# A change to a kernel

A Trainium2 kernel in raw Bass. Each change is traced through the code before it is run; then its result is given, and at the end why.

## The inputs

From the reference program:

~~~python
D_MODEL = 1024
BATCH = 1
SEQ = 512
DEPTH = 1
HEAD_DIM = 64
N_Q_HEADS = D_MODEL // HEAD_DIM
N_KV_HEADS = N_Q_HEADS // 4
D_CONV = D_MODEL
CONV_WIDTH = 3
WINDOW = 128
BLOCK = 128
D_FF = ((8 * D_MODEL // 3 + 127) // 128) * 128
EPS = 1e-6
SPLITS = [D_CONV, D_CONV, D_CONV,
          N_Q_HEADS * HEAD_DIM, N_KV_HEADS * HEAD_DIM, N_KV_HEADS * HEAD_DIM,
          D_MODEL, D_MODEL]
D_IN = sum(SPLITS)
kernel_name = "hybrid_gated_conv_swa_encoder_block"
_drawn_inputs = setup_inputs
def setup_inputs(seed: int = 0) -> dict:
    key = jax.random.key(seed)
    ks = jax.random.split(key, 16)
    nrm = jax.random.normal
    f32 = jnp.float32
    L, D = DEPTH, D_MODEL
    return {
        "x": nrm(ks[0], (BATCH, SEQ, D), f32),
        "c": nrm(ks[1], (BATCH, D), f32),
        "w_ada": nrm(ks[2], (L, D, 6 * D), f32) * (0.5 * D ** -0.5),
        "b_ada": nrm(ks[3], (L, 6 * D), f32) * 0.01,
        "norm1_gain": 1.0 + 0.02 * nrm(ks[4], (L, D), f32),
        "w_in": nrm(ks[5], (L, D, D_IN), f32) * D ** -0.5,
        "conv_w": nrm(ks[6], (L, CONV_WIDTH, D_CONV), f32) * CONV_WIDTH ** -0.5,
        "q_gain": 1.0 + 0.02 * nrm(ks[7], (L, HEAD_DIM), f32),
        "k_gain": 1.0 + 0.02 * nrm(ks[8], (L, HEAD_DIM), f32),
        "sink": 0.5 * nrm(ks[9], (L, N_Q_HEADS), f32),
        "w_o": nrm(ks[10], (L, D, D), f32) * D ** -0.5,
        "norm2_gain": 1.0 + 0.02 * nrm(ks[11], (L, D), f32),
        "w_up": nrm(ks[12], (L, D, 2 * D_FF), f32) * D ** -0.5,
        "ffn_conv_w": nrm(ks[13], (L, CONV_WIDTH, D_FF), f32) * CONV_WIDTH ** -0.5,
        "ffn_conv_b": 0.01 * nrm(ks[14], (L, D_FF), f32),
        "w_down": nrm(ks[15], (L, D_FF, D), f32) * D_FF ** -0.5,
    }
def setup_inputs(seed=0):
    import zlib
    import numpy as np
    out = dict(_drawn_inputs(seed))
    spreads = {}
    factors = {'b_ada': 4.606,
     'norm1_gain': 7.692,
     'q_gain': 200.0,
     'k_gain': 200.0,
     'sink': 8.0,
     'norm2_gain': 64.0,
     'ffn_conv_b': 200.0}
    for name, (base, spread) in spreads.items():
        noise = np.random.default_rng([zlib.crc32(name.encode()), seed]).standard_normal(out[name].shape)
        drawn = base * np.exp(spread * noise) if base else spread * noise
        out[name] = __import__('jax').numpy.asarray(drawn.astype(out[name].dtype))
    for name, factor in factors.items():
        out[name] = (out[name] * factor).astype(out[name].dtype)
    return out
~~~

## The kernel

This version passes the check below. Parts that the changes do not touch are left out, as marked.

~~~python
import concourse.bass as bass
from concourse import mybir
from contextlib import ExitStack
import numpy as np
class Tally:
    def __init__(self, eng, sem):
        self.eng, self.sem, self.n, self.turn = eng, sem, 0, 0
    def enter(self, i, per):
        self.start, self.per, self.turn = self.n, per, i * per
    def leave(self, turns):
        assert self.n - self.start == self.per, (self.n - self.start, self.per)
        self.n, self.turn = self.start + turns * self.per, 0
    def inc(self, ins):
        ins.then_inc(self.sem, 1)
        self.n += 1
    def link(self, ins):
        self.inc(ins)
        self.eng.wait_ge(self.sem, self.turn + self.n)
def encoder_block(nc, x, c, w_ada, b_ada, norm1_gain, w_in, conv_w, q_gain, k_gain, sink, w_o,
# ... lines 20 to 22 left out
    MUL, ADD, SUB, MAX = ALU.mult, ALU.add, ALU.subtract, ALU.max
    P = 128
    S, D = x.shape[1], x.shape[2]
    KT = D // P
    NB = S // P
    HD = q_gain.shape[1]
    H = D // HD
    KV = H // 4
    HG = H // KV
# ... lines 32 to 34 left out
    EPS = 1e-6
    BAND = 3 * P
    MASKED = -1e35
    GELU_C, GELU_S = 0.044715, float(np.sqrt(2 / np.pi))
    RS = 1.0 / np.sqrt(HD)
    COL_B, COL_C, COL_U, COL_Q = 0, D, 2 * D, 3 * D
    COL_K = 4 * D
    COL_V = COL_K + KV * HD
    COL_GA = COL_V + KV * HD
    COL_GB = COL_GA + D
    NM = 6
    P_MIX = 0
    P_WO = P_MIX + NM * KV
    P_UP = P_WO + D // PC
    P_DOWN = P_UP + 2 * (FF // PC)
    CH = [8, 8, FT - 16]
    P_END = P_DOWN + len(CH) * (D // PC)
# ... lines 52 to 63 left out
    with ctx:
        def sb(name, shape, dt=fp32, into=ctx):
            return into.enter_context(nc.sbuf_tensor(name, shape, dt))
# ... lines 67 to 70 left out
        x_nat = sb("x_nat", [P, NB, D], into=start)
# ... lines 72 to 81 left out
        bias = sb("bias", [P, HG, BAND], into=mixer)
# ... lines 83 to 85 left out
        ada = sb("ada", [P, 2, D], into=mixer)
        acc = sb("acc", [P, D], into=mixer)
# ... lines 88 to 99 left out
        h_hi = sb("h_hi", [P, KT, S], f32r)
        h_lo = sb("h_lo", [P, KT, S], f32r)
        xT = sb("xT", [P, KT, S])
# ... lines 103 to 106 left out
        mod = sb("mod", [P, 6 * KT])
        amp = sb("amp", [P, 2, KT])
        c_act = sb("c_act", [P, 2, KT])
        ident = sb("ident", [P, P])
        ones = sb("ones", [P, P])
        sink_b = sb("sink_b", [P, H])
        ndist = sb("ndist", [P, BAND])
        st = sb("st", [P, 8, 16])
        sm = sb("sm", [P, 7, NB, HG])
        a_buf = sb("a_buf", [P, 2, S])
# ... lines 117 to 120 left out
        hT = x_nat[:, :, :].rearrange("p b d -> p (b d)").rearrange("p (k n) -> p k n", n=S)
# ... lines 122 to 126 left out
        bank = [ctx.enter_context(nc.psum_tensor(f"bank{i}", [P, S], fp32)) for i in range(8)]
        SC, TB, OB, MB = (2, 3), (4, 5), 6, 7
# ... lines 129 to 136 left out
        const_done = sem("const_done")
# ... lines 138 to 144 left out
        x_sq = sem("x_squared")
        x_rstd, xd_done, xr_done = sem("x_rstd"), sem("x_diag"), sem("x_rstd_spread")
        r_copy, xr_pool = sem("x_rstd_copied"), sem("x_normed_by_pool")
        ada_begun0 = sem("first_product")
        kvq_in = [sem(f"kvq_loaded{k}") for k in range(4)]
        kv_h, kv_l, q0_h, q0_l = sem("kv_high"), sem("kv_low"), sem("q_weights_high"), sem("q_weights_low")
        amp_half = sem("amp_half")
        kq_done, kn_half = sem("k_gains"), sem("k_normed_once")
        kv_done, kv_sq, red_done, amp_done = sem("kv_done"), sem("k_squared"), sem("mod_reduced"), sem("amp_done")
        xt_done, xt_out = sem("x_transposed"), sem("xt_copied")
# ... lines 155 to 157 left out
        h_f, h_h, h_ready = sem("h_float"), sem("h_high"), sem("h_ready")
        var_ready, root_ready = sem("var_ready"), sem("root_ready")
# ... lines 160 to 169 left out
        m_hi_pool = sem("merged_high_by_pool")
        m_hi, m_lo, m_lo_dve = sem("merged_high"), sem("merged_low"), sem("merged_low_last")
        x2_done, x2_sq, sum_done, ss_done, diag_done, r_done = (sem("x2"), sem("x2_squared"), sem("x2_summed"),
                                                                sem("norm2_sums"), sem("diag"), sem("rstd_spread"))
        wo_half, x2_half, sq_half, sum_half = (sem("wo_half"), sem("x2_half"), sem("x2_half_squared"),
                                               sem("x2_half_summed"))
        t2_done, h2_h, h2_f = sem("h2_scaled"), sem("h2_high"), sem("h2_float")
        h2_ready, h2_ready_pool = sem("h2_ready"), sem("h2_ready_by_pool")
        a_free, b_free = sem("act_drained_ffn"), sem("dve_drained_ffn")
        conv_done, f_sq, z_done, f_th = sem("ffn_conv"), sem("ffn_squared"), sem("gelu_arg"), sem("gelu_tanh")
        ffn_tiles = sem("ffn_tiles")
        yt_done = sem("y_transposed")
        act_done, dve_done, pool_done = sem("act_steps"), sem("dve_steps"), sem("pool_steps")
# ... lines 183 to 188 stand in the diff
            return bank[OB if (n, u) == (P_MIX + 1, 0) else u][:, :]
        def v_heads(b):
            return bank[2 + b][:, PC:2 * PC].rearrange("p (j d) -> p j d", d=HD)
        def slot_of(n):
            return n % 2 if n < P_UP else 2 if n == P_UP else (n + 1) % 2
        def raw(n):
            return third_raw[:, :, :] if slot_of(n) == 2 else w_raw[:, slot_of(n), :, :]
        def hi_of(n, u):
            return third_hi[:, u, :, :] if slot_of(n) == 2 else w_hi[:, slot_of(n), u, :, :]
        def lo_of(n, u):
            return third_lo[:, u, :, :] if slot_of(n) == 2 else w_lo[:, slot_of(n), u, :, :]
        def in_slot(n):
# ... lines 201 to 203 left out
        def wo_parts(k):
            if k < HT:
                return k_st[:, 0, k, :], k_st[:, 1, k, :]
            return h_hi[:, k, :], h_lo[:, k, :]
# ... lines 208 to 213 left out
        def tb(f):
            return (a_buf, b_buf)[f % 4 // 2][:, f % 2, :]
# ... lines 216 to 248 left out
        def _(sp):
# ... lines 250 to 272 left out
            for b in range(NB):
                sp.dma_start(x_nat[:, b, :], x[0, b * P:(b + 1) * P, :]).then_inc(x_in[b], 16)
# ... lines 275 to 280 left out
            def ada_tiles(i):
                by_tile = w_ada[0, :, 0:2 * D].rearrange("(k p) (s n) -> p k s n", p=P, s=2)
# ... lines 283 to 299 left out
            def ada_load(c, k):
# ... lines 301 to 310 left out
                sp.dma_start(ada[:, k % 2, :],
                             w_ada[0, k * P:(k + 1) * P, (c + 2) * D:(c + 3) * D]).then_inc(ada_in[k % 2], 16)
# ... lines 313 to 322 left out
            for n in range(D // PC):
# ... lines 324 to 339 left out
        def _(pool):
            steps = Tally(pool, pool_done)
# ... lines 342 to 346 left out
            def low_by_halves(n, u):
                pool.wait_ge(hi_ready, 2 * n + u + 1)
                for k in (slice(0, HT), slice(HT, KT)):
                    ins = pool.tensor_tensor(lo_of(n, u)[:, k, :], raw(n)[:, k, u * P:(u + 1) * P],
                                             hi_of(n, u)[:, k, :], SUB)
                ins.then_inc(lo_ready, 1)
            steps.link(pool.memset(ident[:, :], 0.0))
            pool.affine_select(out=ident[:, :], in_=ident[:, :], compare_op=ALU.not_equal, fill=1.0, base=0,
                               pattern=[[-1, P]], channel_multiplier=1).then_inc(const_done, 1)
            pool.memset(ones[:, :], 1.0).then_inc(const_done, 1)
            pool.iota(ndist[:, :], pattern=[[-1, BAND]], base=P, channel_multiplier=1,
                      allow_small_or_imprecise_dtypes=True).then_inc(const_done, 1)
            pool.wait_ge(dist_done, 1)
            steps.link(pool.affine_select(out=ndist[:, :], in_=ndist[:, :], compare_op=ALU.is_ge, fill=MASKED,
                                          base=2 * P, pattern=[[-1, BAND]], channel_multiplier=1))
            steps.link(pool.affine_select(out=ndist[:, :], in_=ndist[:, :], compare_op=ALU.is_ge, fill=MASKED,
                                          base=0, pattern=[[1, BAND]], channel_multiplier=-1))
            def start_low(t):
                pool.wait_ge(kv_h, t + 1)
                pool.tensor_tensor(kv_lo[:, t, :], kv_raw[t % 4], kv_hi[:, t, :], SUB).then_inc(kv_l, 1)
                pool.wait_ge(*((q0_h, t + 1) if t < KT - 1 else (hi_ready, 2)))
# ... lines 368 to 378 stand in the diff
            for h in range(HG):
                slope = float(np.float32(2.0 ** (-8.0 * (h + 1) / H)))
                pool.tensor_scalar(bias[:, h, :], ndist[:, :], slope, 1.0, MUL, MUL).then_inc(bias_done, 1)
            pool.wait_ge(kn_half, 1)
            for u in range(2):
                low_by_halves(P_MIX + 2, u)
            for g in range(KV):
                for i in range(2 * len(kinds(g))):
                    if pair_of(g, i // 2) + 2 <= P_WO:
                        low_by_halves(pair_of(g, i // 2) + 2, i % 2)
                    if i == 8 and g < KV - 1:
                        pool.wait_ge(score_free, (g + 1) * NB * HG + 2)
                        pool.tensor_scalar(bias[:, :, :], bias[:, :, :], 2.0 ** (-8 * HG // H), 1.0,
# ... lines 392 to 408 left out
            for f in range(1, KT, 2):
                pool.wait_ge(h2_f, f // 2 + 1)
                pool.tensor_tensor(h_lo[:, f, half(0)], tb(f)[:, half(0)], h_hi[:, f, half(0)],
# ... lines 412 to 418 left out
        def _(act):
            steps = Tally(act, act_done)
            def high(i, per, n, units=(0, 1)):
# ... lines 422 to 429 left out
                for u in units:
                    act.activation(hi_of(n, u), raw(n)[:, :, u * P:(u + 1) * P],
                                   ACT.Copy).then_inc(hi_ready, 1)
            act.wait_ge(c_t, 1)
            act.activation(c_act[:, 1, :], bank[5][:, 0:KT], ACT.Tanh, scale=0.5).then_inc(c_th, 1)
            def table_of_roots():
                act.activation(st[:, 5, 15:16], ones[:, 0:1], ACT.Sqrt)
            act.wait_ge(const_done, 2)
            table_of_roots()
            for b in range(NB):
                act.wait_ge(x_in[b], 16)
                act.activation(h_hi[:, 2 * b:2 * b + 2, :].rearrange("p k n -> p (k n)"), x_nat[:, b, :], ACT.Square,
                               accum_out=st[:, 0, b:b + 1]).then_inc(x_sq, 1)
            roots = 0
            def root(i, per, n, cols, src, dst):
                act.wait_ge(var_ready, at(i, per, n + 1))
# ... lines 446 to 465 stand in the diff
                if i:
# ... lines 467 to 494 stand in the diff
                    first_product(t // 2 + 2)
            def unit(n, u):
                act.wait_ge(units_done, 2 * n + u + 1)
            def query(q, u):
                unit(pair_of(q - 1, 4) if q else 0, u)
                if q:
                    act.wait_ge(s_done, q * NB * HG)
                for o in range(2):
                    r = slice(o * HD, (o + 1) * HD)
                    act.activation(q_st[r, 2 * u + o, :], bank[u][r, :], ACT.Copy).then_inc(q_hi, 1)
                if q == 1:
                    act.wait_ge(ssq_done, 2)
# ... lines 507 to 514 left out
            root(None, 0, 1, NB * KV, 1, 2)
# ... lines 516 to 518 left out
            act.activation(a_buf[:, 0, :], unit_bank(pair_of(0, 0), 0), ACT.Copy).then_inc(g_act, 1)
            for b in range(NB):
                act.wait_ge(kn_ready, b + 1)
                act.activation(v_st[:, b, :, 0, :], v_heads(b), ACT.Copy).then_inc(v_high, 1)
            def key_high(j):
                act.wait_ge(kt_done, j + 1)
                act.activation(k_st[:, 0, j, :], bank[OB + j % 2][:, :], ACT.Identity,
                               scale=c_act[:, 1, 0:1]).then_inc(kh_done, 1)
            for g in range(KV):
                def conv_c(u):
                    unit(pair_of(g, 0), u)
                    act.wait_ge(mix_free, g * 2 + 1 + u)
                    act.activation(a_buf[:, u, :], unit_bank(pair_of(g, 0), u), ACT.Copy).then_inc(g_act, 1)
                def exps(b):
                    w = BAND if 0 < b < NB - 1 else 2 * P
                    act.wait_ge(shift_ready, g * NB + (b + 1))
                    for h in range(HG):
                        act.activation(prob[:, b % 2, h, 0:w], prob[:, b % 2, h, 0:w], ACT.Exp,
                                       bias=sm[:, 1, b, h:h + 1], accum_out=sm[:, 3, b, h:h + 1]).then_inc(exp_done, 1)
                    act.activation(sm[:, 4, b, :], sm[:, 2, b, :], ACT.Exp).then_inc(exp_done, 1)
                def normalise(b):
                    w = P * len(TS[b])
                    act.wait_ge(n_ready, g * NB + (b + 1))
                    for h in range(HG):
                        act.activation(prob[:, b % 2, h, 0:w], prob[:, b % 2, h, 0:w], ACT.Identity,
                                       scale=sm[:, 5, b, h:h + 1]).then_inc(p_ready, 1)
                def turned_high(ts):
                    for t in ts:
                        act.wait_ge(t_done, g * NT + (t + 1))
                        act.activation(pt_hi[:, t % 2, :], bank[TB[t % 2]][:, :], ACT.Copy).then_inc(pt_h, 1)
                def heads_low(b):
# ... lines 550 to 552 left out
                    for o in range(2):
                        act.activation(y_buf[o * HD:(o + 1) * HD, :, b * P:(b + 1) * P],
                                       bank[OB][HD:P, :].rearrange("p (u o q) -> p u o q", u=2, o=2)[:, :, o, :],
                                       ACT.Copy).then_inc(out_low, 1)
                def gate(kind, u):
# ... lines 558 to 562 left out
                    act.activation(b_buf[:, u, :], bank[u][:, :], ACT.Tanh, scale=0.5).then_inc(g_act, 1)
                for slot in range(slots(g) + 1):
# ... lines 565 to 567 left out
                    if g == 0 and slot == Q0_NORM:
                        root(None, 0, 2, NB * HG, 1, 2)
# ... lines 570 to 591 left out
                    if g < KV - 1 and slot == Q_TURN[1]:
                        root(None, 0, 3 + g, NB * HG, 1, 2)
# ... lines 594 to 596 left out
            for k in range(HT, KT):
                act.wait_ge(mix_free, k + 3)
                act.activation(h_hi[:, k, :], merged[:, k, :], ACT.Copy).then_inc(m_hi, 1)
            table_of_roots()
            for n in range(D // PC):
                high(None, 0, P_WO + n + (2 if n == D // PC - 1 else 1))
                if n == D // PC - 2:
                    high(None, 0, P_UP)
                for f in (2 * n, 2 * n + 1):
# ... lines 606 to 613 left out
                    act.activation(b_buf[:, f % 2, :], xT[:, f, :],
                                   ACT.Square).then_inc(a_free if f in (2, 3) else x2_sq, 1)
            def square_half(i):
                c, f, _ = WO_HALVES[i]
                act.wait_ge(x2_half, i + 1)
                act.wait_ge(sum_done, f - 2)
                act.activation(b_buf[:, f % 2, half(c)], xT[:, f, half(c)], ACT.Square).then_inc(sq_half, 1)
            def h2_high(m):
                c, f = m // KT, m % KT
                act.wait_ge(t2_done, m + 1)
                act.activation(h_hi[:, f, half(c)], tb(f)[:, half(c)], ACT.Identity,
                               bias=mod[:, 3 * KT + f:3 * KT + f + 1]).then_inc(h2_h, 1)
                if by_pool(m):
                    act.activation(tb(f)[:, half(c)], tb(f)[:, half(c)], ACT.Identity,
                                   bias=mod[:, 3 * KT + f:3 * KT + f + 1]).then_inc(h2_f, 1)
            square_half(0)
            square_half(1)
            root(None, 0, 2 + KV, 2, 1, 2)
            square_half(2)
            for m in range(2 * KT):
# ... lines 634 to 636 left out
                if m == 4:
                    root(None, 0, 3 + KV, 2, 1, 2)
            with act.Fori(0, FF // PC) as j:
                U = 2 * P_UP
                for u in range(2):
                    act.wait_ge(units_done, j * 4 + (U + u + 1))
                    act.activation(pad[u][:, 1:S + 1], bank[2 + u][:, :], ACT.Copy).then_inc(a_free, 1)
                high(j, 2, P_UP + 2)
                for u in range(2):
                    act.wait_ge(conv_done, j * 2 + (u + 1))
                    act.activation(b_buf[:, u, :], a_buf[:, u, :], ACT.Square).then_inc(f_sq, 1)
                for u in range(2):
                    act.wait_ge(z_done, j * 2 + (u + 1))
                    act.activation(b_buf[:, u, :], b_buf[:, u, :], ACT.Tanh,
                                   scale=GELU_C * GELU_S).then_inc(f_th, 1)
                high(j, 2, P_UP + 3)
            def store(q):
# ... lines 654 to 656 left out
                for u in range(2):
                    act.wait_ge(yt_done, 2 * q + u + 1)
                    act.activation(stage[:, :, u * P:(u + 1) * P],
                                   bank[4 + 2 * (q % 2) + u][:, :].rearrange("p (b n) -> p b n", b=NB),
                                   ACT.Copy).then_inc(a_free, 1)
# ... lines 662 to 671 left out
                if n == P_DOWN + 6:
                    store(1)
                if n == P_DOWN + 10:
                    store(2)
            store(3)
            for s in range(2):
                act.wait_ge(out_dma[s], 64)
        @block.tensor
        def _(pe):
            def three(dst, w_h, w_l, rhs_hi, rhs_lo, first, last):
                pe.matmul(dst, w_h, rhs_hi, start=first, stop=False)
                pe.matmul(dst, w_h, rhs_lo, start=False, stop=False)
                return pe.matmul(dst, w_l, rhs_hi, start=False, stop=last)
# ... lines 685 to 703 stand in the diff
            def mod_turn(i):
                pe.wait_ge(gemv_done, (KT - 1) * (i + 1))
# ... lines 706 to 712 stand in the diff
                first, last = t == 0, t == KT - 1
                pe.wait_ge(h_h, t + 1)
                pe.wait_ge(*((q0_l, t + 1) if not last else (lo_ready, 2)))
                for u in range(2):
                    pe.matmul(bank[u][:, :], w_hi[:, 0, u, t, :], h_hi[:, t, :], start=first, stop=False)
                    pe.matmul(bank[u][:, :], w_lo[:, 0, u, t, :], h_hi[:, t, :], start=False, stop=False)
                def query_low_row():
                    pe.wait_ge(h_ready, t + 1)
                    for u in range(2):
                        mm = pe.matmul(bank[u][:, :], w_hi[:, 0, u, t, :], h_lo[:, t, :], start=False, stop=last)
                        if last:
                            mm.then_inc(units_done, 1)
                pe.wait_ge(kv_l, t + 1)
                for b in range(NB):
# ... lines 727 to 732 left out
                    pe.matmul(kv_bank(b), h_hi[:, t, tokens], kv_hi[:, t, :], start=first, stop=False)
                    pe.matmul(kv_bank(b), h_hi[:, t, tokens], kv_lo[:, t, :], start=False, stop=False)
                if not last:
                    query_low_row()
                for b in range(NB):
                    mm = pe.matmul(kv_bank(b), h_lo[:, t, b * P:(b + 1) * P], kv_hi[:, t, :], start=False, stop=last)
                    if last:
                        mm.then_inc(kv_done, 1)
            def three_k(n, u, ks):
                for k in ks:
                    mm = three(unit_bank(n, u), w_hi[:, n % 2, u, k, :], w_lo[:, n % 2, u, k, :],
                               h_hi[:, k, :], h_lo[:, k, :], k == 0, k == KT - 1)
                return mm
            def query_turn(q, u):
# ... lines 747 to 749 left out
                for b in range(NB):
                    mm = pe.transpose(bank[MB][:, b * P:(b + 1) * P],
                                      merged[:, 2 * max(q, 1) + u, b * P:(b + 1) * P], ident[:, :])
                mm.then_inc(ssq_done, 1)
            def key_turn(j):
# ... lines 755 to 761 left out
                for b in range(NB):
                    mm = pe.transpose(bank[OB + j % 2][:, b * P:(b + 1) * P],
                                      k_n[:, b, j].rearrange("p o d -> p (o d)"), ident[:, :])
                mm.then_inc(kt_done, 1)
            def ada_turn(c, a):
                pe.wait_ge(ada_done, (c + 1) * (KT - 1))
                pe.wait_ge(m_free, ada_use(c, a))
                for f in range(HT):
                    mm = pe.transpose(bank[MB][:, f * P:(f + 1) * P],
                                      acc[:, (a * HT + f) * P:(a * HT + f + 1) * P], ident[:, :])
                mm.then_inc(mod_done, 1)
            for g in range(KV):
# ... lines 774 to 790 left out
                def unit_half(i, u, a):
                    mm = three_k(pair_of(g, i), u, range(4 * a, 4 * a + 4))
                    if a:
                        mm.then_inc(units_done, 1)
                def scores(b, hs):
                    j0, j1 = max(b - 1, 0) * P, min(b + 2, NB) * P
                    for h in hs:
# ... lines 798 to 801 left out
                        dst = bank[SC[h % 2]][:, 0:j1 - j0]
                        for p in range(2):
                            mm = pe.matmul(dst, q_st[:, h, b * P:(b + 1) * P],
                                           k_st[:, p, bass.ds(g, 1), j0:j1].rearrange("p a n -> p (a n)"),
                                           start=(p == 0), stop=(p == 1))
                        mm.then_inc(s_done, 1)
                def turn(b, i):
# ... lines 809 to 811 left out
                    for h in range(HG):
                        mm = pe.transpose(bank[TB[t % 2]][:, h * P:(h + 1) * P],
                                          prob[:, b % 2, h, i * P:(i + 1) * P], ident[:, :])
                    mm.then_inc(t_done, 1)
                def values(b, i):
# ... lines 817 to 824 left out
                    hi_lo = (bank[OB][:, :], v_st[:, kb, g], pt_hi[:, t % 2, :])
                    hi = (bank[OB][0:HD, :], v_st[:, kb, g, 0, :], pt_lo[:, t % 2, :])
                    for n, args in enumerate((hi, hi_lo) if last else (hi_lo, hi)):
                        mm = pe.matmul(*args, start=(i == 0 and n == 0), stop=(last and n == 1))
                    if last:
                        mm.then_inc(pv_done, 1)
# ... lines 831 to 860 left out
            def tile_k(n, u, k, dst, rhs, k_off, first, last, t=slice(0, S)):
                hi, lo = rhs(k_off + k)
                return three(bank[dst][:, t], hi_of(n, u)[:, k, :], lo_of(n, u)[:, k, :],
                             hi[:, t], lo[:, t], first, last)
            def h_parts(k):
                return h_hi[:, k, :], h_lo[:, k, :]
            def g_parts(k):
                return g_hi[:, k, :], g_lo[:, k, :]
            def pair(i, per, n, banks, rhs, kn=8, k_off=0, first=True, last=True, between=None):
                for u in range(2):
                    pe.wait_ge(lo_ready, at(i, 2 * per, 2 * n + u + 1))
                    for k in range(kn):
                        mm = tile_k(n, u, k, banks[u], rhs, k_off, first and k == 0, last and k == kn - 1)
                        if between and (u, k) == (1, 3):
                            between()
                    mm.then_inc(units_done, 1)
            pe.wait_ge(score_free, 2 + KV * NB * HG)
            pe.wait_ge(lo_ready, 2 * P_WO + 2)
            for k in range(KT):
                pe.wait_ge(*((m_lo, k + 1) if k < KT - 2 else (m_lo_dve, k + 3 - KT)))
                for u in range(2):
                    mm = tile_k(P_WO, u, k, WO_BANK[u], wo_parts, 0, k == 0, k == KT - 1)
                    if k == KT - 1:
                        mm.then_inc(units_done, 1)
            pe.wait_ge(g_act, 6 * KV)
            for n in range(1, D // PC - 1):
# ... lines 887 to 889 left out
            def sum_turn(c):
                pe.wait_ge(sum_half, 2 * c + 2)
                for b in range(2):
                    mm = pe.transpose(bank[6 + c][:, b * P:(b + 1) * P],
                                      y_buf[:, 0, c * HS + b * P:c * HS + (b + 1) * P], ident[:, :])
                mm.then_inc(ss_done, 1)
            def spread(c):
                pe.wait_ge(diag_done, 2 * c + 2)
                pe.matmul(bank[1 - c][:, 0:HS], ones[:, :], y_buf[:, 1, half(c)], start=True,
                          stop=True).then_inc(r_done, 1)
            for i, (c, f, dst) in enumerate(WO_HALVES):
# ... lines 901 to 903 left out
                for k in range(KT):
                    mm = tile_k(P_WO + f // 2, f % 2, k, dst, wo_parts, 0, k == 0, k == KT - 1, half(c))
# ... lines 906 to 909 left out
                mm.then_inc(units_done if c else wo_half, 1)
            pe.wait_ge(a_free, 2)
            pe.wait_ge(lo_ready, 2 * P_UP + 2)
            def up_half(n, dst, c, k):
                for u in range(2):
                    mm = tile_k(n, u, k, dst + u, h_parts, 0, k == 0, k == KT - 1, half(c))
                    if c == 1 and k == KT - 1:
                        mm.then_inc(units_done, 1)
# ... lines 918 to 940 left out
            def turn_out(i, q, u):
                pe.wait_ge(ffn_tiles, i * 4 + (FT + 2 * q + u + 1))
                pe.wait_ge(a_free, i * 4 + (2 + FT - 2 + 2 * q))
                for b in range(NB):
                    mm = pe.transpose(bank[4 + 2 * q + u][:, b * P:(b + 1) * P],
                                      (a_buf, y_buf)[q][:, u, b * P:(b + 1) * P], ident[:, :])
                mm.then_inc(yt_done, 1)
# ... lines 948 to 965 left out
        def _(dve):
            steps = Tally(dve, dve_done)
            def variance(cols, ss, scale):
                dve.tensor_scalar(st[:, 1, 0:cols], ss, scale, EPS, MUL, ADD).then_inc(var_ready, 1)
            def from_root(i, per, n, cols, dst, fold=1.0, signal=None):
                v, s, r, t = (st[:, m, 0:cols] for m in (1, 2, 3, 4))
                dve.wait_ge(root_ready, at(i, per, n + 1))
                steps.link(dve.reciprocal(r, s))
                steps.link(dve.scalar_tensor_tensor(t, v, -0.5 * fold, r, MUL, MUL))
                steps.link(dve.tensor_tensor(t, t, r, MUL))
                ins = dve.scalar_tensor_tensor(dst, t, 1.5 * fold, r, ADD, MUL)
                if signal:
                    ins.then_inc(signal, 1)
                else:
                    steps.link(ins)
            for u in range(2):
                dve.memset(pad_f[:, u * (S + 2):(u + 1) * (S + 2)], 0.0).then_inc(mix_free, 1)
            dve.wait_ge(const_done, 3)
            steps.link(dve.tensor_scalar(a_buf[:, 0, 0:BAND], ndist[:, :], -1.0, None, MUL))
            dve.tensor_tensor(ndist[:, :], ndist[:, :], a_buf[:, 0, 0:BAND], ALU.min).then_inc(dist_done, 1)
            dve.wait_ge(c_th, 1)
            steps.link(dve.scalar_tensor_tensor(c_act[:, 0, :], c_act[:, 1, :], 1.0, bank[5][:, 0:KT], ADD, MUL))
            steps.link(dve.tensor_scalar(c_act[:, 0, :], c_act[:, 0, :], 0.5, None, MUL))
            def gemv0(i, ks):
                for k in ks:
                    n = i * (KT // 2) + k // 2
                    dve.wait_ge(ada0_in[n % RING], 32 * (n // RING) + 32)
                    if n == 0 and k == 0:
                        dve.tensor_scalar(bank[MB][:, :], ada0[:, 0, 0].rearrange("p s n -> p (s n)"),
                                          c_act[:, 0, 0:1], None, MUL).then_inc(ada_begun0, 1)
                        continue
                    if k == 1:
                        dve.wait_ge(ada_begun0, i + 1)
                    else:
                        dve.wait_ge(gemv_done, (KT - 1) * i + k - 1)
                    dve.scalar_tensor_tensor(bank[MB][:, :] if k < KT - 1 else acc0[:, :],
                                             ada0[:, n % RING, k % 2].rearrange("p s n -> p (s n)"),
                                             c_act[:, 0, k:k + 1], bank[MB][:, :], MUL, ADD).then_inc(gemv_done, 1)
            def mods(i):
                dve.wait_ge(red_done, i + 1)
                sums = bank[OB][:, 0:4].rearrange("p (s u) -> p s u", s=2)
                steps.link(dve.tensor_reduce(bank[OB][:, 0:4], bank[OB][:, :].rearrange("p (f n) -> p f n", n=P),
                                             AX.X, ADD))
                m2, b2 = (v.rearrange("p (s k) -> p s k", s=2)[:, :, 2 * i:2 * i + 2]
                          for v in (mod[:, 0:2 * KT], par[:, PA_B:PA_B + 2 * KT]))
                steps.inc(dve.tensor_tensor(m2, sums, b2, ADD))
                for u in range(2):
                    t = 2 * i + u
                    ins = dve.scalar_tensor_tensor(amp[:, 0, t:t + 1], sums[:, 1, u:u + 1], par[:, PA_G1 + t:PA_G1 + t + 1],
                                                   amp[:, 1, t:t + 1], MUL, ADD)
                    ins.then_inc((amp_half, amp_done)[u], 1)
            def h_low(t):
# ... lines 1018 to 1028 stand in the diff
            for t in range(KT):
                i = t // 2
                if t % 2 == 0:
                    mods(i)
                    if i < KT // 2 - 1:
                        gemv0(i + 1, range(1, 3))
                    h_low(t)
                    if i < KT // 2 - 1:
                        gemv0(i + 1, range(3, 5))
                else:
                    h_low(t)
                    if i < KT // 2 - 1:
                        gemv0(i + 1, range(5, KT))
# ... lines 1042 to 1047 left out
            def query_sums(q, u):
                dve.wait_ge(ssq_done, q * 2 + (u + 1))
                dve.wait_ge(var_ready, 2 + q)
                dve.tensor_reduce(st[:, 0, :].rearrange("p (b h) -> p b h", b=NB)[:, :, 2 * u:2 * u + 2],
                                  bank[MB][:, :].rearrange("p (b h d) -> p b h d", b=NB, h=2),
                                  AX.X, ADD).then_inc(m_free, 1)
                if u:
                    dve.wait_ge(m_free, q_use(q, 1) + 1)
                    variance(NB * HG, st[:, 0, :], 1.0 / HD)
            def query_norm(q):
                from_root(None, 0, 2 + q, NB * HG, sm[:, 6, :, :].rearrange("p b h -> p (b h)"), RS)
            def ada_sums(c, a):
                dve.wait_ge(mod_done, 2 * c + a + 1)
                dve.tensor_reduce(st[:, 7, a * HT:(a + 1) * HT],
                                  bank[MB][:, :].rearrange("p (f n) -> p f n", n=P), AX.X, ADD).then_inc(m_free, 1)
                if a:
                    dve.wait_ge(m_free, ada_use(c, 1) + 1)
                    steps.link(dve.tensor_tensor(mod[:, (c + 2) * KT:(c + 3) * KT], st[:, 7, 0:KT],
                                                 par[:, PA_B + (c + 2) * KT:PA_B + (c + 3) * KT], ADD))
            def gemv(c, k):
# ... lines 1068 to 1075 left out
                dve.scalar_tensor_tensor(acc[:, :], ada[:, k % 2, :], c_act[:, 0, k:k + 1], acc[:, :],
                                         MUL, ADD).then_inc(ada_done, 1)
# ... lines 1078 to 1081 left out
            steps.link(dve.tensor_reduce(st[:, 0, :], k_sq.rearrange("p (a d) -> p a d", d=HD), AX.X, ADD))
            variance(NB * KV, st[:, 0, :], 1.0 / HD)
            query_sums(0, 0)
            from_root(None, 0, 1, NB * KV, st[:, 6, :])
            for b in range(NB):
                dve.wait_ge(kv_done, b + 1)
                for o in range(2):
                    dve.tensor_tensor(k_n[:, b, :, o], kv_bank(b)[:, 0:PC].rearrange("p (j d) -> p j d", d=HD),
                                      st[:, 6, b * KV:(b + 1) * KV].unsqueeze(2).to_broadcast([P, KV, HD]),
# ... lines 1091 to 1095 left out
            def key_low(j):
                dve.wait_ge(kh_done, j + 1)
                dve.wait_ge(kq_done, 1)
                dve.scalar_tensor_tensor(k_st[:, 1, j, :], bank[OB + j % 2][:, :], c_act[:, 1, 0:1], k_st[:, 0, j, :],
                                         MUL, SUB).then_inc(kl_done, 1)
            dve.wait_ge(sink_in, 16)
            for g in range(KV):
                def take(b, hs):
                    w = P * len(TS[b])
                    c0 = P if b == 0 else 0
                    for h in hs:
# ... lines 1107 to 1109 left out
                        dve.scalar_tensor_tensor(prob[:, b % 2, h, 0:w], bank[SC[h % 2]][:, 0:w], sm[:, 6, b, h:h + 1],
                                                 bias[:, h, c0:c0 + w], MUL, ADD).then_inc(score_free, 1)
                def shift(b):
                    w = P * len(TS[b])
                    dve.wait_ge(score_free, g * (NB * HG) + (b * HG + HG + 2))
                    steps.link(dve.tensor_reduce(sm[:, 0, b, :], prob[:, b % 2, :, 0:w], AX.X, MAX))
                    steps.link(dve.tensor_tensor(sm[:, 0, b, :], sm[:, 0, b, :], sink_b[:, bass.ds(g * HG, HG)], MAX))
                    steps.link(dve.tensor_scalar(sm[:, 1, b, :], sm[:, 0, b, :], -1.0, None, MUL))
                    dve.tensor_tensor(sm[:, 2, b, :], sm[:, 1, b, :], sink_b[:, bass.ds(g * HG, HG)],
                                      ADD).then_inc(shift_ready, 1)
                def row_factors(b):
                    dve.wait_ge(exp_done, (g * NB + b + 1) * (HG + 1))
                    steps.link(dve.tensor_tensor(sm[:, 5, b, :], sm[:, 3, b, :], sm[:, 4, b, :], ADD))
                    dve.reciprocal(sm[:, 5, b, :], sm[:, 5, b, :]).then_inc(n_ready, 1)
                def turned_low(ts):
                    for t in ts:
                        dve.wait_ge(pt_h, g * NT + (t + 1))
                        dve.tensor_tensor(pt_lo[:, t % 2, :], bank[TB[t % 2]][:, :], pt_hi[:, t % 2, :],
                                          SUB).then_inc(t_free, 1)
                def heads_out(b):
                    dve.wait_ge(out_low, g * (2 * NB) + (2 * b + 2))
                    for o in range(2):
                        dst = y_buf[o * HD:(o + 1) * HD, :, b * P:(b + 1) * P]
                        by_parity = bank[OB][0:HD, :].rearrange("p (u o q) -> p u o q", u=2, o=2)
                        dve.tensor_tensor(dst, by_parity[:, :, o, :],
                                          dst, ADD).then_inc(o_free, 1)
                def conv_in(u):
                    dve.wait_ge(units_done, 2 * pair_of(g, 1) + u + 1)
                    dve.wait_ge(g_act, act_drains(g, "C", u))
                    dve.tensor_tensor(pad[u][:, 1:S + 1], bank[u][:, :], a_buf[:, u, :], MUL).then_inc(g_dve, 1)
                def taps(u):
# ... lines 1141 to 1143 left out
                    steps.link(dve.tensor_scalar(a_buf[:, u, :], pad[u][:, 0:S], w(0), None, MUL))
                    for tap in (1, 2):
                        steps.link(dve.scalar_tensor_tensor(a_buf[:, u, :], pad[u][:, tap:tap + S], w(tap),
                                                            a_buf[:, u, :], MUL, ADD))
                def conv_out(u):
                    dve.wait_ge(units_done, 2 * pair_of(g, 2) + u + 1)
                    dve.scalar_tensor_tensor(a_buf[:, u, :], bank[u][:, :], 0.5, a_buf[:, u, :],
                                             MUL, MUL).then_inc(g_dve, 1)
                def gate_a(u):
                    dve.wait_ge(g_dve, g * 4 + (u + 3))
                    dve.wait_ge(g_act, act_drains(g, "A", u))
                    dve.scalar_tensor_tensor(a_buf[:, u, :], b_buf[:, u, :], 1.0, a_buf[:, u, :],
                                             ADD, MUL).then_inc(ma_done, 1)
                def merge(u):
                    dve.wait_ge(g_act, act_drains(g, "G", u))
                    dve.wait_ge(ma_done, g * 2 + (u + 1))
                    steps.link(dve.scalar_tensor_tensor(b_buf[:, u, :], b_buf[:, u, :], 1.0, y_buf[:, u, :], ADD, MUL))
                    dve.scalar_tensor_tensor(merged[:, bass.ds(g * 2 + u, 1), :].rearrange("p a n -> p (a n)"),
                                             b_buf[:, u, :], 0.5, a_buf[:, u, :], MUL, ADD).then_inc(mix_free, 1)
# ... lines 1163 to 1208 left out
            steps.link(dve.scalar_tensor_tensor(amp[:, 1, :], mod[:, 4 * KT:5 * KT], 1.0, par[:, PA_G2:PA_G2 + KT],
                                                ADD, MUL))
            for k in range(KT - 2, KT):
                dve.wait_ge(m_hi, k - HT + 1)
                dve.tensor_tensor(h_lo[:, k, :], merged[:, k, :], h_hi[:, k, :], SUB).then_inc(m_lo_dve, 1)
            for f in range(KT - 1):
                if f < KT - 2:
                    dve.wait_ge(units_done, 2 * P_WO + f + 1)
                    dve.scalar_tensor_tensor(xT[:, f, :], bank[WO_BANK[f]][:, :], mod[:, 2 * KT + f:2 * KT + f + 1],
                                             xT[:, f, :], MUL, ADD).then_inc(b_free if f in (4, 5) else x2_done, 1)
                if f in (1, 3):
                    ada_sums(KV - 1, f // 2)
                if f >= 1:
# ... lines 1222 to 1226 left out
                    square_add(dve, g_, sum_done, y_buf, b_buf, ADD)
            def residual_half(i):
# ... lines 1229 to 1233 left out
                dve.scalar_tensor_tensor(xT[:, f, half(c)], bank[src][:, half(c)], mod[:, 2 * KT + f:2 * KT + f + 1],
                                         xT[:, f, half(c)], MUL, ADD).then_inc(x2_half, 1)
            def sum_of(i):
                c, f, _ = WO_HALVES[i]
# ... lines 1238 to 1242 left out
                dve.tensor_tensor(y_buf[:, 0, half(c)], y_buf[:, 0, half(c)], b_buf[:, f % 2, half(c)],
                                  ADD).then_inc(sum_half, 1)
            def factors(c):
                dve.wait_ge(ss_done, c + 1)
                steps.link(dve.tensor_reduce(st[:, 0, 0:2], bank[6 + c][:, 0:HS].rearrange("p (b n) -> p b n", n=P),
                                             AX.X, ADD))
                variance(2, st[:, 0, 0:2], 1.0 / D)
# ... lines 1250 to 1262 left out
            def h2_low(m):
                c, f = m // KT, m % KT
                dve.wait_ge(h2_h, m + 1)
                dve.scalar_tensor_tensor(h_lo[:, f, half(c)], tb(f)[:, half(c)],
                                         mod[:, 3 * KT + f:3 * KT + f + 1], h_hi[:, f, half(c)],
                                         ADD, SUB).then_inc(h2_ready, 1)
# ... lines 1269 to 1291 left out
            with dve.Fori(0, FF // PC) as j:
                steps.enter(j, STEPS_UP)
                for u in range(2):
# ... lines 1295 to 1300 left out
                    dve.scalar_tensor_tensor(a_buf[:, u, :], pad[u][:, 2:S + 2], w(PA_FW + 2 * FT), a_buf[:, u, :],
                                             MUL, ADD).then_inc(conv_done, 1)
                for u in range(2):
                    dve.wait_ge(f_sq, j * 2 + (u + 1))
                    dve.scalar_tensor_tensor(b_buf[:, u, :], b_buf[:, u, :], 1.0 / GELU_C, a_buf[:, u, :],
                                             ADD, MUL).then_inc(z_done, 1)
# ... lines 1307 to 1320 left out
            with dve.Fori(0, 2) as i:
                for q in range(2):
                    for u in range(2):
                        f = 2 * q + u
                        dve.wait_ge(units_done, i * 12 + (2 * P_DOWN + 6 * q + 4 + u + 1))
                        dve.scalar_tensor_tensor((a_buf, y_buf)[q][:, u, :], bank[2 * q + u][:, :],
                                                 mod[:, bass.ds(i * 4 + (5 * KT + f), 1)],
                                                 xT[:, bass.ds(i * 4 + f, 1), :].rearrange("p a n -> p (a n)"),
                                                 MUL, ADD).then_inc(ffn_tiles, 1)
def square_add(dve, f, sum_done, y_buf, b_buf, ADD):
    if f == 0:
        return
    if f == 1:
        ins = dve.tensor_tensor(y_buf[:, 0, :], b_buf[:, 0, :], b_buf[:, 1, :], ADD)
    else:
        dve.wait_ge(sum_done, f - 1)
        ins = dve.tensor_tensor(y_buf[:, 0, :], y_buf[:, 0, :], b_buf[:, f % 2, :], ADD)
    ins.then_inc(sum_done, 1)
_INS = ["x", "c", "w_ada", "b_ada", "norm1_gain", "w_in", "conv_w", "q_gain", "k_gain", "sink", "w_o",
        "norm2_gain", "w_up", "ffn_conv_w", "ffn_conv_b", "w_down"]
def kernel(**inputs):
# ... lines 1342 to 1347 left out
    for name in _INS:
        a = _np.ascontiguousarray(inputs[name])
        arrays[f"in_{name}_dram"] = a
        args.append(nc.dram_tensor(f"in_{name}_dram", a.shape, _mybir.dt.from_np(a.dtype), kind="ExternalInput").ap())
# ... lines 1352 to 1356 left out
~~~

## The check

Each version is built for the chip and then run in the instruction-level simulator with its race detector on. The run must end, and the outputs must be finite and agree with the reference within bounds. A version can fail by a data race, a semaphore race, a deadlock, NaN or inf, wrong values, a read of memory that it has not written, or a refusal by the build. The simulator fills memory that was never written with NaN and refuses most reads of bytes that still belong to an earlier tile. The race detector takes semaphore waits and drains, with what follows from them, as order. Queue order serves between TensorE's matmuls and transposes, except in the row-tile case below; on another engine it does not order a compute instruction's write after an earlier compute instruction's read, whatever the distance. It also counts as data races, when nothing orders them, two engines on one PSUM bank and 32-partition quadrant, reads included; two matmuls from different row tiles of one tiling mode into one bank and quadrant; and two Pool instructions in which different Q7 cores both read or both write the same 16 partitions, the cores being counted from each operand's start partition. A wait on an engine's compute instruction covers its earlier compute instructions. Most reads of SBUF or PSUM bytes last written under another tensor's name are refused, padding included.

## Change 1, to the kernel above

~~~diff
--- before.py
+++ after.py
@@ -183,6 +183,11 @@
         HS = S // 2
         WO_BANK = [2, 3, 0, 1, 4, 5]
         WO_HALVES = [(0, 6, 6), (0, 7, 7), (1, 6, 4), (1, 7, 5)]
+        X_BANK = [0, 1, 2, 3, TB[0], OB]
+        def x_bank(m):
+            return bank[X_BANK[m % len(X_BANK)]]
+        def h_float(t):
+            return hT[:, t, :] if t else a_buf[:, 1, :]
         def kv_bank(b):
             return bank[2 + b][:, :]
         def unit_bank(n, u):
@@ -368,11 +373,23 @@
                 ins = pool.tensor_tensor(w_lo[:, 0, :, t, :], w_raw[:, 0, t, :].rearrange("p (u n) -> p u n", u=2),
                                          w_hi[:, 0, :, t, :], SUB)
                 ins.then_inc(*((q0_l, 1) if t < KT - 1 else (lo_ready, 2)))
+            v, e, r, t = (st[:, m, 0:NB] for m in (1, 2, 3, 4))
+            steps.link(pool.memset(e, -0.5))
+            pool.wait_ge(x_sq, NB)
+            ins = pool.tensor_scalar(v, st[:, 0, 0:NB], 1.0 / D, EPS, MUL, ADD)
+            ins.then_inc(var_ready, 1)
+            pool.wait_ge(var_ready, 1)
+            pool.tensor_tensor(r, v, e, ALU.pow).then_inc(root_ready, 1)
+            pool.wait_ge(root_ready, 1)
+            steps.link(pool.tensor_tensor(t, v, r, MUL))
+            steps.link(pool.tensor_tensor(t, t, r, MUL))
+            steps.link(pool.tensor_scalar(t, t, -0.5, 1.5, MUL, ADD))
+            pool.tensor_tensor(st[:, 5, 0:NB], t, r, MUL).then_inc(x_rstd, 1)
             pool.wait_ge(r_copy, 1)
             pool.wait_ge(xt_done, KT)
             for t in range(KT):
                 pool.wait_ge(xt_out, t + 1)
-                pool.tensor_tensor(hT[:, t, :], xT[:, t, :], a_buf[:, 0, :], MUL).then_inc(xr_pool, 1)
+                pool.tensor_tensor(h_float(t), xT[:, t, :], a_buf[:, 0, :], MUL).then_inc(xr_pool, 1)
                 start_low(t)
             low(None, 0, P_MIX + 1)
             pool.wait_ge(kv_done, NB)
@@ -446,20 +463,20 @@
                 act.activation(st[:, dst, 0:cols], st[:, src, 0:cols], ACT.Sqrt).then_inc(root_ready, 1)
             def x_out(m):
                 act.wait_ge(xt_done, m + 1)
-                act.activation(xT[:, m, :], bank[m % 4][:, :], ACT.Copy).then_inc(xt_out, 1)
+                act.activation(xT[:, m, :], x_bank(m)[:, :], ACT.Copy).then_inc(xt_out, 1)
             def start_high(t):
                 act.wait_ge(kvq_in[t % 4], 32 * (t // 4) + 32)
                 act.activation(kv_hi[:, t, :], kv_raw[t % 4], ACT.Copy).then_inc(kv_h, 1)
                 ins = act.activation(w_hi[:, 0, :, t, :], w_raw[:, 0, t, :].rearrange("p (u n) -> p u n", u=2), ACT.Copy)
                 ins.then_inc(*((q0_h, 1) if t < KT - 1 else (hi_ready, 2)))
             def h_high(t):
-                act.wait_ge(amp_done, t // 2 + 1)
+                act.wait_ge((amp_half, amp_done)[t % 2], t // 2 + 1)
                 act.wait_ge(xr_pool, t + 1)
-                act.activation(h_hi[:, t, :], hT[:, t, :], ACT.Identity, bias=mod[:, t:t + 1],
+                act.activation(h_hi[:, t, :], h_float(t), ACT.Identity, bias=mod[:, t:t + 1],
                                scale=amp[:, 0, t:t + 1]).then_inc(h_h, 1)
                 if t:
                     act.wait_ge(h_ready, t)
-                act.activation(bank[OB][:, :], hT[:, t, :], ACT.Identity, bias=mod[:, t:t + 1],
+                act.activation(bank[OB][:, :], h_float(t), ACT.Identity, bias=mod[:, t:t + 1],
                                scale=amp[:, 0, t:t + 1]).then_inc(h_f, 1)
             def first_product(i):
                 act.wait_ge(ada0_in[i * (KT // 2) % RING], 32 * (i * (KT // 2) // RING) + 32)
@@ -467,28 +484,28 @@
                     act.wait_ge(gemv_done, (KT - 1) * i)
                 act.activation(bank[MB][:, :], ada0[:, i * (KT // 2) % RING, 0].rearrange("p s n -> p (s n)"),
                                ACT.Identity, scale=c_act[:, 0, 0:1]).then_inc(ada_begun0, 1)
-            x_out(0)
-            root(None, 0, 0, NB, 1, 2)
-            x_out(1)
+            for m in range(4):
+                x_out(m)
             act.wait_ge(x_rstd, 1)
             for b in range(NB):
                 act.activation(a_buf[:, 1, b * P:(b + 1) * P], ident[:, :], ACT.Identity,
                                scale=st[:, 5, b:b + 1]).then_inc(xd_done, 1)
-            for m in range(2, 4):
+            for m in range(4, 6):
                 x_out(m)
             act.wait_ge(xr_done, 1)
-            act.activation(a_buf[:, 0, :], bank[4][:, :], ACT.Copy).then_inc(r_copy, 1)
+            act.activation(a_buf[:, 0, :], bank[5][:, :], ACT.Copy).then_inc(r_copy, 1)
             start_high(0)
             act.wait_ge(par_t, 2)
             for t, (r0, n) in enumerate(((0, ROWS1), (ROWS1, ROWS2))):
                 act.activation(par[:, r0:r0 + n], bank[5][:, (t + 1) * P:(t + 1) * P + n], ACT.Copy).then_inc(par_c, 1)
-            for m in range(4, KT):
+            for m in range(6, KT):
                 x_out(m)
-            first_product(1)
             for t in range(KT):
                 if t == KT - 1:
                     high(None, 0, 1)
                 h_high(t)
+                if t == 0:
+                    first_product(1)
                 if t < KT - 1:
                     start_high(t + 1)
                 if t in (1, 3):
@@ -685,19 +702,25 @@
             pe.wait_ge(const_done, 1)
             pe.wait_ge(c_in, 16)
             pe.transpose(bank[5][:, 0:KT], par_rows[0:KT, 0:P], ident[0:KT, 0:KT]).then_inc(c_t, 1)
+            def idle_turns(dst, n):
+                for _ in range(n):
+                    pe.transpose(bank[dst][:, 0:P], ident[:, :], ident[:, :])
+            idle_turns(X_BANK[-1], 20)
             for b in range(NB):
                 pe.wait_ge(x_in[b], 16)
             for m in range(KT):
-                if m >= 4:
-                    pe.wait_ge(xt_out, m - 3)
+                if m >= len(X_BANK):
+                    pe.wait_ge(xt_out, m - len(X_BANK) + 1)
                 for b in range(NB):
-                    mm = pe.transpose(bank[m % 4][:, b * P:(b + 1) * P], x_nat[:, b, m * P:(m + 1) * P], ident[:, :])
+                    mm = pe.transpose(x_bank(m)[:, b * P:(b + 1) * P], x_nat[:, b, m * P:(m + 1) * P], ident[:, :])
                 mm.then_inc(xt_done, 1)
-                if m == 3:
-                    pe.wait_ge(const_done, 2)
-                    pe.wait_ge(xd_done, NB)
-                    pe.matmul(bank[4][:, :], ones[:, :], a_buf[:, 1, :], start=True, stop=True).then_inc(xr_done, 1)
+            pe.wait_ge(ada_begun0, 1)
+            idle_turns(5, 6)
+            pe.wait_ge(const_done, 2)
+            pe.wait_ge(xd_done, NB)
+            pe.matmul(bank[5][:, :], ones[:, :], a_buf[:, 1, :], start=True, stop=True).then_inc(xr_done, 1)
             pe.wait_ge(par_in, 16 * 10)
+            pe.wait_ge(r_copy, 1)
             for t, n in enumerate((ROWS1, ROWS2)):
                 pe.transpose(bank[5][:, (t + 1) * P:(t + 1) * P + n], par_rows[0:n, t * P:(t + 1) * P],
                              ident[0:n, 0:n]).then_inc(par_t, 1)
@@ -706,7 +729,9 @@
                 for f in range(4):
                     mm = pe.transpose(bank[OB][:, f * P:(f + 1) * P], acc0[:, f * P:(f + 1) * P], ident[:, :])
                 mm.then_inc(red_done, 1)
+            pe.wait_ge(xt_out, len(X_BANK))
             mod_turn(0)
+            idle_turns(TB[0], 10)
             pe.wait_ge(xt_out, KT)
             pe.wait_ge(par_c, 2)
             for t in range(KT):
@@ -1018,11 +1043,7 @@
                 dve.wait_ge(h_f, t + 1)
                 dve.tensor_tensor(h_lo[:, t, :], bank[OB][:, :], h_hi[:, t, :], SUB).then_inc(h_ready, 1)
             dve.wait_ge(dve_done, steps.n)
-            gemv0(0, range(2))
-            dve.wait_ge(x_sq, NB)
-            variance(NB, st[:, 0, 0:NB], 1.0 / D)
-            from_root(None, 0, 0, NB, st[:, 5, 0:NB], signal=x_rstd)
-            gemv0(0, range(2, KT))
+            gemv0(0, range(KT))
             dve.wait_ge(par_c, 2)
             steps.link(dve.scalar_tensor_tensor(amp[:, 1, :], par[:, PA_B + KT:PA_B + 2 * KT], 1.0,
                                                 par[:, PA_G1:PA_G1 + KT], ADD, MUL))
~~~

### Trace

**1. The hunks in order.**
- Helpers: `X_BANK = [0, 1, 2, 3, 4, 6]`, `x_bank(m)`, and `h_float(t)`, which is `a_buf[:, 1, :]` for t = 0 and `hT` otherwise.
- Pool: norm-1 variance, power and correction steps on `st` rows 1 to 5. Semaphores are `var_ready`, `root_ready`, `x_rstd`. The product now goes to `h_float(t)`.
- Act: `x_out` reads `x_bank(m)`. `h_high` waits on `(amp_half, amp_done)[t % 2]` and reads `h_float(t)`.
- Act order: four copies first, `root(None, 0, 0, ...)` gone, spread read from bank 5, `first_product(1)` after `h_high(0)`.
- PE: idle transposes into banks 6, 5 and 4; six transpose banks; spread matmul in bank 5; new waits on `ada_begun0`, `r_copy`, `xt_out`.
- DVE: the norm-1 variance and root leave; `gemv0(0, range(KT))` stays whole.

**2. Do the Pool statistics have their inputs and order?**
`e` is `st[:, 2, 0:4]`, written by a linked memset. `v` reads `st[:, 0, 0:4]` after `pool.wait_ge(x_sq, NB)`, which covers all four accumulations. The power waits `var_ready` 1, the product waits `root_ready` 1, and the rest are linked up to the last write of `st[:, 5, 0:4]`. Act's table touch writes `st[:, 5, 15:16]`, which is disjoint. Operands are in SBUF, which Pool may reach. The Trainium skill does not say whether Pool has `ALU.pow`, so that stays a small doubt.

**3. Do the shared counts still fit?**
Pool brings `var_ready` and `root_ready` to 1. The removed Act root and DVE variance had brought them to 1 as well. The key root still waits `var_ready` 2. DVE's next increment follows `kv_done`, which needs `h_h`, hence `xr_pool`, hence Pool's steps. Pool's waits for 1 cannot be met by that increment. The counts agree.

**4. Is the six-bank rotation safe?**
m = 0..7 uses banks 0, 1, 2, 3, 4, 6, 0, 1. For m = 6 PE waits `xt_out` 1, for m = 7 it waits 2, which are the copies out of banks 0 and 1. The 20 idle turns write bank 6 columns 0 to 127 before m = 5 on the same engine, and PE matmuls complete in program order. `mod_turn(0)` writes bank 6 after `pe.wait_ge(xt_out, len(X_BANK))`, so x_out(5) has read it. The same count covers x_out(4) before idle turns in bank 4.

**5. Does bank 5 lose data still wanted?**
It holds c in columns 0 to 7, read by Act's Tanh and by DVE's linked product. `pe.wait_ge(ada_begun0, 1)` is met by DVE's first gemv product, issued after DVE waited for `c_th` and for its own linked reads. Act's `first_product(1)` waits `gemv_done` 7, so it cannot supply that 1. The spread is then copied out, and the par transposes follow `pe.wait_ge(r_copy, 1)`. Closed by those two waits.

**6. Is `a_buf[:, 1, :]` free for the first product?**
Act writes the diagonals there and PE reads them in the spread matmul. Pool waits `r_copy` 1, which follows `xr_done`. Its later input `a_buf[:, 0, :]` is ready by the same wait. DVE's early use of `a_buf[:, 0, 0:BAND]` ends at `dist_done`, which Pool awaits before signalling `x_rstd`, which Act awaits before overwriting. The bytes stay under one name. For t ≥ 1, `hT` overlays `x_nat`: Pool has waited `xt_done` 8 and `x_sq` 4, so both readers are finished.

**7. Can the moved product block?**
DVE runs mods(0), which needs `red_done` 1 from PE. PE needs `xt_out` 6 and `par_t` work, both supplied by Act before `h_high`. Act's `h_high(0)` needs `amp_half` 1 and `xr_pool` 1. `first_product(1)` then needs `gemv_done` 7, already reached by gemv0(0). DVE's `gemv0(1, range(1, 3))` waits `ada_begun0` 2 and gets it. No cycle shows.

**8. What does `amp_half` cover?**
In `mods(0)` DVE sets `sums = bank[OB][:, 0:4]`. The u = 0 instruction reads `sums[:, 1, 0:1]`, writes `amp[:, 0, 0:1]` and raises `amp_half` to 1. The u = 1 instruction reads `sums[:, 1, 1:2]`, again from bank 6, and raises `amp_done` to 1. For `h_high(0)` Act now waits `amp_half` ≥ 1, so `amp[:, 0, 0:1]` and the earlier `mod` write are covered. The values it uses are right.

**9. Does anything else in `h_high(0)` need the second instruction finished?**
Its second activation writes `bank[OB][:, :]`, all of bank 6. Between the two activations stands only `if t: act.wait_ge(h_ready, t)`, skipped at t = 0. The other wait, `xr_pool` 1, comes from Pool, whose chain holds `r_copy` and `xt_out` but nothing after DVE's `amp_half`. So DVE's u = 1 read of bank 6 column 3 and Act's write of that column are unordered. The former `amp_done` wait covered this read.

**10. Do later trips repeat it?**
At t = 2 Act waits `amp_half` 2 and `h_ready` 2. DVE raises `h_ready` 2 in `h_low(1)`, ahead of `mods(1)`, so the u = 1 read in mods(1) is again uncovered. At t = 6, `amp_half` 4 and `h_ready` 6 leave the same gap. Odd trips wait `amp_done`, and are sound. The Trainium skill's PSUM page also counts a ScalarE write against a VectorE read in one bank and quadrant as a collision. Act's preceding 512-element activation makes real overlap unlikely in time, but elapsed time gives the detector no order.

**11. Weighing.**
Counts, rotation, bank 5 and `a_buf` all close on printed waits. The `pow` operand is an unsupported doubt, not a finding. The missing order in bank 6 exists on every schedule, first at t = 0, between DVE's second amp instruction and Act's float copy. A data race on PSUM bank `OB` is the expected first failure.

Verdict before the run: it fails with a data race (chance of passing: 7 in 100).

### Result

The version failed with a data race.

~~~text
PsumBankConflict: PSUM bank conflict (core 0): Activation WRITE(bank6) and the earlier DVE READ(bank6) both use PSUM bank 6, partitions 0-31, and nothing orders them: the earlier instruction is DVE instruction #19 and engine Activation is only synchronized with DVE instructions through #18.
Prior Instruction I-5128 : DVE TensorScalarPtr out=[dt.float32@amp_set+1:[[16, 128], [1, 1]]] in=[dt.float32@bank6_set+3:[[512, 128], [1, 1]], dt.float32@par_set+57:[[186, 128], [1, 1]], dt.float32@amp_set+9:[[16, 128], [1, 1]]] op0=AluOpType.mult reverse0=False op1=AluOpType.add reverse1=False apply_transpose=False is_tensor_scalar_addr=False is_scalar_tensor_tensor=True is_tensor_tensor_scan=False negate_second_output=False  update:S[amp_done]++1
Current Instruction I-739 : ACT Activation out=[dt.float32@bank6_set:[[512, 128], [1, 512]]] in=[dt.float32@a_buf_set+512:[[1024, 128], [1, 512]], dt.float32@mod_set:[[48, 128], [1, 1]], dt.float32@amp_set:[[16, 128], [1, 1]], 0] func=ActivationFunctionType.Identity  update:S[h_float]++1
~~~

## Trying a fix

Steps 9 and 10 found this. DVE #19 is I-5128, the u = 1 read of bank6+3 that raises `amp_done`; I-739 is `h_high(0)`'s float copy. The `amp_half` wait covers DVE through #18 only. That copy needs `amp_done` on every even trip.

~~~diff
--- before.py
+++ after.py
@@ -477,4 +477,5 @@
                 if t:
                     act.wait_ge(h_ready, t)
+                act.wait_ge(amp_done, t // 2 + 1)
                 act.activation(bank[OB][:, :], h_float(t), ACT.Identity, bias=mod[:, t:t + 1],
                                scale=amp[:, 0, t:t + 1]).then_inc(h_f, 1)
~~~

Before each write to bank 6, Act now waits for the u = 1 read of the same `mods`. The rounded copy keeps its earlier `amp_half` wait. DVE raises `amp_done` directly after `amp_half`, with no wait on Act between them, so no cycle arises; on odd trips the wait repeats one already met. No count changes. The remaining risk is a hidden fault in the Pool power step or in the bank rotation, which read as sound. Chance of passing: 85 in 100.

The patched version passed the check.

The run confirms the cure: the bank 6 race is gone and no later fault shows; the patched version was not run on a chip. The `h_hi` activation still starts on `amp_half` at even trips, so only the float copy's early start is given up.

## Why change 1 failed

The check's rule on two engines in one PSUM bank and quadrant decides the case, and the Trainium skill's PSUM page says that such accesses collide on the chip when they meet in time. Before the change, Act waited on every trip for `amp_done`, raised by the last reader of `sums` in `mods`. Whether the two would meet was not run: the 512-element activation makes overlap unlikely, but nothing guarantees it.

The trace in hindsight. The forecast was right, and step 9 decided it. Step 10 recounts correctly: `h_low(1)` raises `h_ready` 2 before `mods(1)`.

Step 7 is false in "`par_t` work, both supplied by Act": `par_t` is raised by PE's own transposes. What PE takes from Act before `mod_turn(0)` is `xd_done` 4, `r_copy` 1 and `xt_out` 6. Its conclusion of no cycle stands. Step 1 is wrong that `gemv0(0, range(KT))` "stays whole": the change joins two calls, `gemv0(0, range(2))` and `gemv0(0, range(2, KT))`, into one.

The patched version keeps the Pool `ALU.pow` and passes, which settles step 2's doubt for the build and simulator only. Step 10's repeats share step 9's repair.

To carry over. When a wait is moved to an earlier signal of the same producer, list every later instruction the old wait also protected, including overwrites of a PSUM bank the producer still reads, and see that each one that the earlier signal does not cover is ordered in some other way.
